# A change to a kernel

A Trainium2 kernel in Tile. Each change is traced through the code before it is run; then its result is given, and at the end why.

## The inputs

From the reference program:

~~~python
D_MODEL = 1024
BATCH = 1
SEQ = 1024
DEPTH = 1
CHUNK = 64
Q_BLOCK = 128
HEAD_DIM = 64
N_HEADS_FOX = 8
N_HEADS_DSA = 8
IDX_HEADS = 8
IDX_DIM = 64
TOPK_MAX = 256
ROPE_THETA = 10000.0
N_GROUPS = 4
EXPERTS_PER_GROUP = 8
N_EXPERTS = N_GROUPS * EXPERTS_PER_GROUP
TOP_K_INNER = 2
D_EXPERT = 512
EPS = 1e-6
W_FOX = N_HEADS_FOX * HEAD_DIM
W_DSA = N_HEADS_DSA * HEAD_DIM
IN_SPLITS = (W_FOX, W_FOX, W_FOX, N_HEADS_FOX,
             W_DSA, HEAD_DIM, HEAD_DIM,
             IDX_HEADS * IDX_DIM, IDX_DIM, IDX_HEADS,
             D_MODEL, D_MODEL)
IN_COLS = 3 * W_FOX + N_HEADS_FOX + W_DSA + 2 * HEAD_DIM + IDX_HEADS * IDX_DIM + IDX_DIM + IDX_HEADS + 2 * D_MODEL
kernel_name = 'streaming_hybrid_fox_dsa_hmoe_block'
~~~

The reference program's inputs, by name, type and shape:

~~~text
x: float32 [1, 1024, 1024]
c: float32 [1, 1024]
positions: int32 [1, 1024]
ada_w: float32 [1, 1024, 6144]
ada_b: float32 [1, 6144]
norm1_g: float32 [1, 1024]
norm2_g: float32 [1, 1024]
w_in: float32 [1, 1024, 4816]
b_fgt: float32 [1, 8]
b_gate: float32 [1, 2048]
qn_fox: float32 [1, 64]
kn_fox: float32 [1, 64]
qn_dsa: float32 [1, 64]
kn_dsa: float32 [1, 64]
w_proj_fox: float32 [1, 512, 1024]
w_proj_dsa: float32 [1, 512, 1024]
w_out: float32 [1, 1024, 1024]
router_w_grp: float32 [1, 1024, 4]
router_b_grp: float32 [1, 4]
router_w_exp: float32 [1, 1024, 32]
router_b_exp: float32 [1, 32]
exp_w1: float32 [1, 32, 1024, 512]
exp_w3: float32 [1, 32, 1024, 512]
exp_w2: float32 [1, 32, 512, 1024]
~~~

## The kernel

This version passes the check below. Parts that the changes do not touch are left out, as marked.

~~~python
import math
from contextlib import ExitStack
import concourse.bass as bass
import concourse.tile as tile
from concourse import mybir
from concourse._compat import with_exitstack
import concourse._compat as _compat
def _quiet(msg, *args, **kwargs):
    pass
_compat.warn_once_per_call_stack = _quiet
_compat.log.warn_once_per_call_stack = _quiet
bass.log.warn_once_per_call_stack = _quiet
F32 = mybir.dt.float32
F32R = mybir.dt.float32r
BF = mybir.dt.bfloat16
F16 = mybir.dt.float16
I32 = mybir.dt.int32
U32 = mybir.dt.uint32
AF = mybir.ActivationFunctionType
OP = mybir.AluOpType
AX = mybir.AxisListType
PSUM = bass.MemoryType.PSUM
P = 128
T = 1024
D = 1024
NT = T // P
KD = D // P
HD = 64
H = 8
CH = 64
NE = 32
NG = 4
DE = 512
EPS = 1e-6
NEG = -1.0e30
LOW = -3.0e38
C_FQ, C_FK, C_FV, C_FL = 0, 512, 1024, 1536
# ... lines 38 to 43 stand in the diff
_TWO_PI = (6.28125, 0.0019340515136718750, 1.2556659146e-06)
@with_exitstack
def kernel_body(ctx, tc, x, c, positions, ada_w, ada_b, norm1_g, norm2_g, w_in, b_fgt, b_gate,
                      qn_fox, kn_fox, qn_dsa, kn_dsa, w_proj_fox, w_proj_dsa, w_out,
                      rw_grp, rb_grp, rw_exp, rb_exp, w1, w3, w2, out, dbg=None):
    nc = tc.nc
    V, A, G, PE = nc.vector, nc.scalar, nc.gpsimd, nc.tensor
    SY = nc.sync
    dbg = dbg or {}
# ... lines 53 to 62 left out
    class Feed:
# ... lines 64 to 68 left out
        def put(self, gen, delay=0):
            self.queue.append([self.u + delay, gen])
        def one(self, force=False):
            for it in sorted(self.queue, key=lambda it: it[0]) if force else self.queue:
                if it not in self.active and (force or it[0] <= self.u):
                    self.active.append(it)
# ... lines 75 to 88 left out
        def unit(self, ns):
# ... lines 90 to 94 left out
            while self.search and self.budget > 0:
                g = self.search.pop(0)
                ns = next(g, None)
                if ns is not None:
                    self.budget -= ns
                    self.search.append(g)
# ... lines 101 to 105 left out
        def drain_search(self):
            while self.search:
                g = self.search.pop(0)
                if next(g, None) is not None:
                    self.search.append(g)
    feed = Feed()
    def bc(ap, shape):
        return ap.to_broadcast(shape)
    def hi_lo(hi, lo, src, ea=A, eb=V):
        if ea is A:
            A.activation(hi, src, AF.Copy)
        else:
            ea.tensor_copy(hi, src)
        eb.tensor_tensor(lo, src, hi.bitcast(F32), op=OP.subtract)
    def mm3(ps, lh, ll, rh, rl, first, last):
        PE.matmul(ps, lh, rh, start=first, stop=False)
        PE.matmul(ps, lh, rl, start=False, stop=False)
        PE.matmul(ps, ll, rh, start=False, stop=last)
    def rsqrt(dst, src, tmp, scale, bias):
        V.tensor_scalar(tmp[0], src, scale, bias, op0=OP.mult, op1=OP.add)
        A.activation(tmp[1], tmp[0], AF.Ln)
        A.activation(dst, tmp[1], AF.Exp, scale=-0.5)
        V.scalar_tensor_tensor(tmp[1], dst, -0.5, tmp[0], op0=OP.mult, op1=OP.mult)
        V.tensor_tensor(tmp[1], tmp[1], dst, op=OP.mult)
        V.scalar_tensor_tensor(dst, tmp[1], 1.5, dst, op0=OP.add, op1=OP.mult)
    def col(ap, n):
        return ap.rearrange("o (j p) -> p (o j)", p=P)
    cp = ctx.enter_context(tc.tile_pool(name="consts", bufs=1))
    jp = cp.tile([P, P], I32, name="jp")
    G.iota(jp, pattern=[[1, P]], base=0, channel_multiplier=-1)
    ident = cp.tile([P, P], F32, name="ident")
    V.tensor_scalar(ident, jp, 0.0, None, op0=OP.is_equal)
    identb = cp.tile([P, P], BF, name="identb")
    V.tensor_copy(identb, ident)
    ones = cp.tile([P, P], F32, name="ones")
    V.memset(ones, 1.0)
    causal = cp.tile([P, P], BF, name="causal")
    V.tensor_scalar(causal, jp, 0.0, NEG, op0=OP.is_gt, op1=OP.mult)
    bgc = cp.tile([P, 16], F32, name="bgc")
    rfq = cp.tile([P, NT, H], F32, name="rfq")
    rdq = cp.tile([P, NT, H], F32, name="rdq")
    dr = ctx.enter_context(tc.tile_pool(name="dr", bufs=1, space=bass.MemoryType.DRAM))
    fq_d = dr.tile([T, 512], F32, name="fq_d")
    dq_d = dr.tile([T, 512], F32, name="dq_d")
    fsum_d = dr.tile([H, T], F32, name="fsum_d")
    h2_d = dr.tile([T, D], F32, name="h2_d")
    gate_d = dr.tile([2 * D, T], F32, name="gate_d")
    mf_d = dr.tile([D, T], F32, name="mf_d")
    mp = ctx.enter_context(tc.tile_pool(name="modp", bufs=1))
    cz = mp.tile([P, KD, 32], F32, name="cz")
    G.memset(cz, 0.0)
# ... lines 157 to 162 left out
    dkh = kvp.tile([P, T], F32R, name="dkh")
    dkl = kvp.tile([P, T], F32R, name="dkl")
# ... lines 165 to 167 left out
    hh = hp.tile([P, KD, T], F32R, name="hh")
    hl = hp.tile([P, KD, T], F32R, name="hl")
    sP = ExitStack()
    sA = ExitStack()
    sa = sA.enter_context(tc.tile_pool(name="sa", bufs=2))
    pt0 = sP.enter_context(tc.tile_pool(name="pt0", bufs=4, space=PSUM))
# ... lines 174 to 177 left out
    def load_x(i):
        if i < NT:
            xts[i] = sa.tile([P, D], F32, name="xt", bufs=NT)
            SY.dma_start(xts[i], x[i * P:(i + 1) * P, :])
    def load_ada(n):
        c0 = n % 2 * D + n // 2 * 256
        src = ada_w[:, c0:c0 + 256].rearrange("(k p) f -> p k f", p=P)
        if 3 <= n < 7:
            adas[n] = []
            for f in (slice(0, 4), slice(4, 8)):
                w = sa.tile([P, D], F32, name="xt", bufs=NT).rearrange("p (k f) -> p k f", k=4)
# ... lines 189 to 199 left out
    posi = sa.tile([P, NT], I32, name="posi", bufs=1)
# ... lines 201 to 203 left out
    SY.dma_start(bcol.rearrange("p a k -> p (a k)"), col(ada_b[:, 0:2 * D], 16))
# ... lines 205 to 213 left out
    def row_load(ap, n, name):
        t = cp.tile([P, n], F32, name=name)
        SY.dma_start(t, bass.AP(tensor=ap.tensor, offset=ap.offset, ap=[[0, P], [1, n]]))
        return t
    csig = sa.tile([P, KD], F32, name="csig", bufs=1)
    A.activation(csig, craw, AF.Exp, scale=-1.0)
    V.tensor_scalar(csig, csig, 1.0, None, op0=OP.add)
    V.reciprocal(csig, csig)
    V.tensor_tensor(cz[:, :, 0], craw, csig, op=OP.mult)
    def ada_cols(w, n, bias, dst, pool1, name1, pool2, name2, work):
        ps = pool1.tile([P, 512], F32, name=name1)
        for k in range(KD):
            q = k % 4
            PE.matmul(ps[q * 32:(q + 1) * 32, :n], cz[:, k, :], w[:, k, :], start=k < 4, stop=k >= 4)
        rows = work.tile([P, 512], F32, name="rows")
        A.activation(rows[:, :n], ps[:, :n], AF.Copy)
        yield
        ps2 = pool2.tile([P, 512], F32, name=name2)
        PE.matmul(ps2[:, :n], ones, rows[:, :n], start=True, stop=False)
        PE.matmul(ps2[:, :n], ones[0:1, :], bias, start=False, stop=True)
        A.activation(dst, ps2[:, :n], AF.Copy)
    xT = aq.tile([P, KD, T], F32, name="xT", bufs=1)
    def norm_x(i):
        xs_ = [xts.pop(i), xts.pop(i + 1)]
        st = sa.tile([P, 4, 2], F32, name="stA")
        for j, xt in enumerate(xs_):
            jx = sa.tile([P, D], BF, name="jx", bufs=1)
            A.activation(jx, xt, AF.Square, accum_out=st[:, 0, j:j + 1])
        yield
        rsqrt(st[:, 1], st[:, 0], (st[:, 2], st[:, 3]), 1.0 / D, EPS)
        V.tensor_scalar(xs_[0], xs_[0], st[:, 1, 0:1], None, op0=OP.mult)
        G.tensor_tensor(xs_[1], xs_[1], bc(st[:, 1, 1:2], [P, D]), op=OP.mult)
        yield
        tps = []
        for j, xt in enumerate(xs_):
            for g in range(2):
                tp = pt0.tile([P, 4, P], F32, name="tp0")
                for q in range(4):
                    k = g * 4 + q
                    PE.transpose(tp[:, q, :], xt[:, k * P:(k + 1) * P], ident)
                tps.append(tp)
        load_ada(3 + i // 2)
        for j in range(2):
            t = slice((i + j) * P, (i + j + 1) * P)
# ... lines 258 to 275 left out
    def rope_tables():
        inv = sa.tile([P, 32], F32, name="inv", bufs=1)
        for j in range(32):
            G.memset(inv[:, j:j + 1], float(_INV_FREQ[j]))
# ... lines 280 to 282 left out
        V.tensor_tensor(ang, bc(posf[:, :, None], [P, NT, 32]), bc(inv[:, None, :], [P, NT, 32]), op=OP.mult)
        nf = sa.tile([P, NT, 32], F32, name="nf", bufs=1)
        ni = sa.tile([P, NT, 32], I32, name="ni", bufs=1)
        V.tensor_scalar(nf, ang, 1.0 / (2 * math.pi), None, op0=OP.mult)
# ... lines 287 to 292 left out
        V.tensor_scalar(ang, ang, math.pi / 2, None, op0=OP.add)
        V.tensor_scalar(sin, ang, math.pi, -2 * math.pi, op0=OP.is_gt, op1=OP.mult)
        V.tensor_tensor(ang, ang, sin, op=OP.add)
# ... lines 296 to 303 left out
    def products(k):
        for i in range(NT):
            t = slice(i * P, (i + 1) * P)
            mm3(ps0[i // 2][:, i % 2, :208], hh[:, k, t], hl[:, k, t], w0h[:, k], w0l[:, k],
                k == 0 and i % 2 == 0, k == KD - 1 and i % 2 == 1)
    def shift_scale(m):
        rows = []
        for n in (2 * m, 2 * m + 1):
            w = adas.pop(n)
            pa = pt0.tile([P, 4, P], F32, name="tp0")
# ... lines 314 to 318 left out
            rows.append(sa.tile([P, 2, P], F32, name="rows"))
# ... lines 320 to 337 left out
    rows = shift_scale(0)
# ... lines 339 to 341 left out
    rows = shift_scale(1)
# ... lines 343 to 345 left out
    rows = shift_scale(2)
# ... lines 347 to 349 left out
    rows = shift_scale(3)
# ... lines 351 to 355 left out
    V.tensor_tensor(knf, knf, qnf, op=OP.mult)
# ... lines 357 to 417 left out
    ptb = pB.enter_context(tc.tile_pool(name="ptB", bufs=2, space=PSUM))
    psx = pB.enter_context(tc.tile_pool(name="psB", bufs=3, space=PSUM))
    def tokens(c0, post, tiles=range(NT)):
        tiles = list(tiles)
# ... lines 422 to 436 left out
        bufs = 1 if name == "t1" else 2
        feed.take(name, bufs)
        return wk.tile([P, H, HD], F32, name=name, bufs=bufs)
    def rope(dst, src, n, i=None, eng=G):
# ... lines 441 to 451 left out
        V.tensor_tensor(d4, s4, c4, op=OP.mult)
# ... lines 453 to 456 left out
    def dup_keys(src, dh, dl, lag):
        sps = []
        for g in range(6):
# ... lines 460 to 469 left out
            if g > 0 and g < 5:
                sp = sps[g - 1]
                tp = ptb.tile([P, 2, 2, P], F32, name="tpB")
# ... lines 473 to 488 left out
    def misc_rest():
# ... lines 490 to 503 left out
        yield from rope(kr, kw, NT, eng=V)
# ... lines 505 to 513 left out
        V.tensor_tensor(ft, fl, ft, op=OP.min)
        A.activation(ft, ft, AF.Exp)
        A.activation(ft, ft, AF.Ln, bias=1.0)
        V.scalar_tensor_tensor(fl, fl, 0.0, ft, op0=OP.min, op1=OP.subtract)
# ... lines 518 to 520 left out
        for g in range(2):
            tp = ptb.tile([P, 4, P], F32, name="tpB")
# ... lines 523 to 531 left out
    xs = sX.enter_context(tc.tile_pool(name="xs", bufs=1, side="right"))
# ... lines 533 to 536 left out
    def turned_heads(src, stack, dst):
# ... lines 538 to 543 left out
        for g in range(2):
            tp = ptb.tile([P, 4, P], F32, name="tpB")
# ... lines 546 to 593 left out
    def select(tiles):
# ... lines 595 to 597 left out
        cnt = xs.tile([P, m], F32, name="cnt_", bufs=2)
# ... lines 599 to 631 left out
    def spread(gen):
        def post(i, ps):
            g = gen(i, ps)
            feed.put(g, next(g) or 0)
        return post
# ... lines 637 to 644 left out
        V.tensor_reduce(dst, sq, axis=AX.X, op=OP.add)
# ... lines 646 to 678 left out
    def gate_chunk(j, after=None):
# ... lines 680 to 765 left out
    def last_gates(q):
# ... lines 767 to 773 left out
        if q == 2:
            feed.drain()
            box.append(fox_turn(units[0], ptb.tile([P, 2, 2, P], F32, name="tpB"),
# ... lines 777 to 787 left out
        live = [[0.0, n, g, max(1.0, float(tot))] for n, (g, tot) in enumerate(streams)]
# ... lines 789 to 851 left out
    wf = fw.enter_context(tc.tile_pool(name="wkF", bufs=2, side="right"))
    psS = fw.enter_context(tc.tile_pool(name="psF", bufs=2, space=PSUM))
    psT = fw.enter_context(tc.tile_pool(name="ptF", bufs=3, space=PSUM))
# ... lines 855 to 889 left out
    def fox_values(u):
# ... lines 891 to 895 left out
        def values():
            j0, nj, pt_, done = ready.pop(0)
            clock.until(lambda: done)
            for j in range(nj):
                for e in range(2):
                    h = 2 * p + e
                    PE.matmul(pv[e * HD:(e + 1) * HD, :], vf[:, j0 + j, h * HD:(h + 1) * HD], pt_[:, j, e],
                              start=j0 + j == 0, stop=j0 + j == b)
            return 268 * nj
        for j0 in range(0, b + 1, 2):
            nj = min(2, b + 1 - j0)
            tp = psT.tile([P, 2, 2, P], F32, name="tpf")
            for j in range(nj):
                for e in range(2):
                    PE.transpose(tp[:, j, e, :], z[e][:, (j0 + j) * P:(j0 + j + 1) * P], ident)
            pt_ = wf.tile([P, 2, 2, P], F32, name="PTf", bufs=4)
            done = []
            evac(pt_[:, :nj], tp[:, :nj], done)
            ready.append((j0, nj, pt_, done))
# ... lines 915 to 919 left out
        t = slice(b * P, (b + 1) * P)
        hi_lo(ofh[:, p, t], ofl[:, p, t], pv, A, V)
    def proj_weights(w, dc, pool, split):
        cs = slice(dc * P, (dc + 1) * P)
# ... lines 924 to 931 left out
        hi_lo(h, l, r, A, G)
# ... lines 933 to 935 left out
    for s_ in range(len(units) + LAG):
        streams = []
        if s_ < len(units):
# ... lines 939 to 941 left out
            streams.append((fox_scores(u, units[s_ + 1] if s_ + 1 < len(units) else None), (u[1] + 1) * 218 + 540))
        if s_ == len(units) - 2:
            pw = {dc: proj_weights(w_proj_fox, dc, pwp, False) for dc in range(2)}
        if s_ >= LAG:
            u = units[s_ - LAG]
            streams.append((fox_values(u), (u[1] + 1) * 482))
# ... lines 948 to 951 left out
    def gate_load(wf, n, dc, t2):
        gt = wf.tile([P, 512], F32, name="gt", bufs=3)
        SY.dma_start(gt, gate_d[n * D + dc * P:n * D + (dc + 1) * P, t2 * 512:(t2 + 1) * 512])
# ... lines 955 to 957 left out
    psT = sD.enter_context(tc.tile_pool(name="ptS", bufs=2, space=PSUM))
    psV = sD.enter_context(tc.tile_pool(name="pvS", bufs=1, space=PSUM))
    psA = sD.enter_context(tc.tile_pool(name="paS", bufs=1, space=PSUM))
    def dsa_q(b):
        q = dl.tile([P, H, HD], F32, name="qd")
        SY.dma_start(q, dq_d[b * P:(b + 1) * P, :])
        V.tensor_tensor(q, q, bc(rdq[:, b, :, None], [P, H, HD]), op=OP.mult)
        st = dl.tile([P, H, 2, HD], F32, name="std")
        hi_lo(st[:, :, 0].bitcast(F32R), st[:, :, 1].bitcast(F32R), q, A, G)
        return st
    def dsa_turn(st):
        qT = dl.tile([P, H, P], F32R, name="qTd")
        for g in range(2):
            tp = psT.tile([P, 4, P], F32, name="tpd")
            for j in range(4):
                PE.transpose(tp[:, j, :], st[:, g * 4 + j], ident)
            A.activation(qT[:, g * 4:g * 4 + 4], tp, AF.Copy)
        return qT
    fw = ExitStack()
    wf = fw.enter_context(tc.tile_pool(name="wkP", bufs=2, side="right"))
    psM = fw.enter_context(tc.tile_pool(name="psP", bufs=4, space=PSUM))
    qs, turned = {}, {}
    for dc in range(KD):
        h, l = pw.pop(dc)
        gts = [gate_load(wf, 0, dc, t2) for t2 in range(2)]
        for t2 in range(2):
            t = slice(t2 * 512, (t2 + 1) * 512)
# ... lines 985 to 987 left out
            pr = wf.tile([P, 512], F32, name="pr")
            V.tensor_tensor(pr, ps, gts[t2], op=OP.mult)
            A.dma_start(mf_d[dc * P:(dc + 1) * P, t], pr)
# ... lines 991 to 994 left out
        if dc == 6:
            turned[0] = dsa_turn(qs.pop(0))
    fw.close()
    oSt.close()
    gmp = ctx.enter_context(tc.tile_pool(name="gmp", bufs=1, side="right"))
    gm = gmp.tile([P, 4 * D], F32, name="gm")
    oSt = ExitStack()
    odp = oSt.enter_context(tc.tile_pool(name="odT", bufs=1, side="right"))
    odh = odp.tile([P, 4, T], F32R, name="odh")
    odl = odp.tile([P, 4, T], F32R, name="odl")
    pwp = oSt.enter_context(tc.tile_pool(name="pwD", bufs=2, side="right"))
    fw = ExitStack()
    wf = fw.enter_context(tc.tile_pool(name="wkS", bufs=2, side="right"))
    psS = fw.enter_context(tc.tile_pool(name="psS", bufs=2, space=PSUM))
    def ada_rest(js):
        for j in js:
            w = wf.tile([P, KD, 256], F32, name="adw")
            c0 = 2 * D + j * 256
# ... lines 1013 to 1016 left out
            for _ in ada_cols(w, 256, br, gm[:, j * 256:(j + 1) * 256], psA, "pa", psA, "pa", wf):
                yield 1
            yield 1
    def dsa_scores(b):
# ... lines 1021 to 1023 left out
        qT = turned.pop(b)
        zs[b] = []
        for h in range(H):
            ps = psS.tile([P, T], F32, name="psd")
            for c0 in range(0, n, 512):
                w = min(512, n - c0)
                PE.matmul(ps[:, c0:c0 + w], qT[:, h], dkh[:, c0:c0 + w], start=True, stop=False)
                PE.matmul(ps[:, c0:c0 + w], qT[:, h], dkl[:, c0:c0 + w], start=False, stop=True)
# ... lines 1032 to 1034 left out
            if h == 5 and b + 1 < NT:
                turned[b + 1] = dsa_turn(qs.pop(b + 1))
                yield 860
    def dsa_values(b):
        z = zs.pop(b)
# ... lines 1040 to 1042 left out
        def values():
            j, pts, done = ready.pop(0)
            clock.until(lambda: len(done) == 2)
            for g in range(2):
                PE.matmul(pv[g * HD:(g + 1) * HD, :], dvt[:, j], pts[g], start=j == 0, stop=j == b)
            return 908
        for j in range(b + 1):
            pts, done = [], []
            for g in range(2):
                tp = psT.tile([P, 4, P], F32, name="tpd")
                for e in range(4):
                    PE.transpose(tp[:, e, :], z[g * 4 + e][:, j * P:(j + 1) * P], ident)
                pt_ = wf.tile([P, 4, P], F32, name="PTd", bufs=4)
                evac(pt_, tp, done)
                pts.append(pt_)
                yield 428
            ready.append((j, pts, done))
# ... lines 1060 to 1063 left out
        t = slice(b * P, (b + 1) * P)
        hi_lo(odh[:, :, t], odl[:, :, t], pv.rearrange("p (e t) -> p e t", e=4), A, V)
    for s_ in range(NT + 1):
        streams = []
        if s_ < NT:
            g = dsa_scores(s_)
            streams.append((g, (s_ + 1) * 109 * (H - 2) + 860))
            for _ in range(2 * (1 if s_ < 4 else 2)):
                clock.tick(next(g))
        if s_ > 0:
            streams.append((dsa_values(s_ - 1), s_ * 1764))
            streams.append((ada_rest((2 * s_ - 2, 2 * s_ - 1)), 6))
# ... lines 1076 to 1079 left out
    dump("gm", gm)
# ... lines 1081 to 1083 left out
    bp = ctx.enter_context(tc.tile_pool(name="blocks", bufs=RAWB))
    def block():
        return bp.tile([P, KD, P], F32, name="block")
    rtp2 = ctx.enter_context(tc.tile_pool(name="route", bufs=1))
# ... lines 1088 to 1092 left out
    wf = fw.enter_context(tc.tile_pool(name="wkM", bufs=2, side="right"))
# ... lines 1094 to 1096 left out
    def scaled_out(k):
        r = wr.tile([P, D], F32, name="wor")
        SY.dma_start(r, w_out[k * P:(k + 1) * P, :])
        G.tensor_tensor(r, r, gm[:, 0:D], op=OP.mult)
        raw_out[k] = r
    def split_out(k, pool):
        wos.append((pool.tile([P, D], F32R, name="woh"), pool.tile([P, D], F32R, name="wol")))
        hi_lo(*wos[k], raw_out.pop(k), A, V)
    mhs, mls = [], []
    for i in range(NT):
        mhs.append(block().bitcast(F32R))
        mls.append(block().bitcast(F32R))
    for dc in range(KD):
        h, l = pw.pop(dc)
        gts = []
        for t2 in range(2):
# ... lines 1113 to 1115 left out
            gts.append((gt, mf))
        for t2 in range(2):
            t = slice(t2 * 512, (t2 + 1) * 512)
# ... lines 1119 to 1124 left out
            for j in range(4):
                i = t2 * 4 + j
                hi_lo(mhs[i][:, dc], mls[i][:, dc], mf[:, j * P:(j + 1) * P], A, V if j % 2 else G)
# ... lines 1128 to 1134 left out
    wf = ho.enter_context(tc.tile_pool(name="wkO", bufs=2, side="right"))
# ... lines 1136 to 1139 left out
    psT = ho.enter_context(tc.tile_pool(name="ptO", bufs=2, space=PSUM))
    psR = ho.enter_context(tc.tile_pool(name="psR", bufs=2, space=PSUM))
    gn = wf.tile([P, D], F32, name="gn", bufs=1)
    A.dma_start(gn, bass.AP(tensor=norm2_g.tensor, offset=norm2_g.offset, ap=[[0, P], [1, D]]))
    V.scalar_tensor_tensor(gm[:, 2 * D:3 * D], gm[:, 2 * D:3 * D], 1.0, gn, op0=OP.add, op1=OP.mult)
# ... lines 1145 to 1147 left out
    rb = wf.tile([NG + NE, 1], F32, name="rb", bufs=1)
    A.dma_start(rb[0:NG], rb_grp.rearrange("o n -> n o"))
    A.dma_start(rb[NG:], rb_exp.rearrange("o n -> n o"))
    rev = cp.tile([P, NG + NE], F32, name="rev")
    G.iota(rev, pattern=[[-1, NG + NE]], base=64, channel_multiplier=0, allow_small_or_imprecise_dtypes=True)
    strict = cp.tile([P, P], BF, name="strict")
    V.tensor_scalar(strict, jp, 0.0, None, op0=OP.is_gt)
    onesb = cp.tile([P, P], BF, name="onesb")
    V.memset(onesb, 1.0)
# ... lines 1157 to 1169 stand in the diff
        m2 = wf.tile([P, 1], F32, name="m2")
        V.tensor_reduce(m2, tmp, axis=AX.X, op=OP.max)
        V.tensor_scalar(oh, tmp, m2, None, op0=OP.is_equal)
    def route(i, lg):
        sm = wf.tile([P, 8], F32, name="smr")
        gmax, gsum, e1, e2, ex, den = (sm[:, j:j + 1] for j in range(6))
        tmp = wf.tile([P, NE], F32, name="rtmp")
        go = wf.tile([P, NG], F32, name="go")
        V.tensor_reduce(gmax, lg[:, :NG], axis=AX.X, op=OP.max)
        first_max(go, lg[:, :NG], gmax, tmp[:, :NG], rev[:, :NG])
        V.tensor_scalar(tmp[:, :NG], lg[:, :NG], gmax, None, op0=OP.subtract)
# ... lines 1181 to 1183 left out
        V.tensor_tensor(el.rearrange("p (g j) -> p g j", g=NG), lg[:, NG:].rearrange("p (g j) -> p g j", g=NG),
                        bc(go[:, :, None], [P, NG, NE // NG]), op=OP.add)
        o1 = wf.tile([P, NE], F32, name="o1")
        o2 = wf.tile([P, NE], F32, name="o2")
        V.tensor_reduce(e1, el, axis=AX.X, op=OP.max)
        first_max(o1, el, e1, tmp, rev[:, :NE])
        V.scalar_tensor_tensor(el, o1, 2 * NEG, el, op0=OP.mult, op1=OP.add)
        V.tensor_reduce(e2, el, axis=AX.X, op=OP.max)
        first_max(o2, el, e2, tmp, rev[:, :NE])
        V.tensor_tensor(ex, e2, e1, op=OP.subtract)
        A.activation(ex, ex, AF.Exp)
        V.scalar_tensor_tensor(den, ex, 1.0, gsum, op0=OP.add, op1=OP.mult)
        V.reciprocal(den, den)
        V.tensor_tensor(ex, ex, den, op=OP.mult)
        V.tensor_tensor(member[:, i], o1, o2, op=OP.add)
        V.tensor_scalar(o2, o2, ex, None, op0=OP.mult)
        V.scalar_tensor_tensor(o1, o1, den, o2, op0=OP.mult, op1=OP.add)
        for part in range(3):
            V.tensor_copy(pay[:, i, :, 2 + part], o1)
            if part < 2:
                V.tensor_tensor(o1, o1, pay[:, i, :, 2 + part], op=OP.subtract)
        yield 9000
# ... lines 1206 to 1219 stand in the diff
        e, w, q = pieces[state["nd"]]
        r = block()
        r = r.rearrange("p k f -> p (k f)")
        if w < 2:
            src = (w1, w3)[w][e, q * 256:(q + 1) * 256, :].rearrange("(k p) f -> p k f", p=P)
            SY.dma_start(r.rearrange("p (k f) -> p k f", k=2), src)
        else:
            SY.dma_start(r, w2[e, q * P:(q + 1) * P, :])
        raws[state["nd"]] = r
        state["nd"] += 1
    def finish_tile(i, ps, xt):
        t = slice(i * P, (i + 1) * P)
        yield 0
        V.tensor_tensor(xt, ps, xt, op=OP.add)
# ... lines 1234 to 1236 left out
        hx = wf.tile([P, D], F32, name="hx")
        A.activation(hx, xt, AF.Square, accum_out=sm[:, 0:1])
        yield 1200
        rsqrt(sm[:, 1:2], sm[:, 0:1], (sm[:, 2:3], sm[:, 3:4]), 1.0 / D, EPS)
        V.scalar_tensor_tensor(hx, xt, sm[:, 1:2], gm[:, 2 * D:3 * D], op0=OP.mult, op1=OP.mult)
        G.tensor_tensor(hx, hx, gm[:, D:2 * D], op=OP.add)
        A.dma_start(h2_d[t, :], hx)
        yield 7500
        hT2 = wf.tile([P, KD, P], F32, name="hT2", bufs=1)
        for g in range(2):
            tp = psT.tile([P, 4, P], F32, name="tpo")
            for j in range(4):
                k = g * 4 + j
                PE.transpose(tp[:, j, :], hx[:, k * P:(k + 1) * P], ident)
            A.activation(hT2[:, g * 4:g * 4 + 4], tp, AF.Copy)
        yield 1200
        pl = psR.tile([P, P], F32, name="pl")
        for k in range(KD):
            PE.matmul(pl[:NG + NE, :], rw[:, k], hT2[:, k], start=k == 0, stop=k == KD - 1)
# ... lines 1256 to 1259 left out
        PE.transpose(pl[:, :NG + NE], lt, ident[:NG + NE, :NG + NE])
# ... lines 1261 to 1264 left out
    def out_tile(i, ps):
        for n in range(2):
            f = slice(n * 512, (n + 1) * 512)
# ... lines 1268 to 1271 left out
    def load_xt(i):
        if i < NT:
            xts[i] = wf.tile([P, D], F32, name="xt2")
# ... lines 1275 to 1277 left out
    for i in range(NT):
        ps = psO.tile([P, D], F32, name="pso")
# ... lines 1280 to 1284 left out
    clock.flush()
    if "h2" in dbg:
        hb = wf.tile([P, NT, D // 4], F32, name="hb", bufs=1)
        for q in range(4):
            SY.dma_start(hb, h2_d[:, q * 256:(q + 1) * 256].rearrange("(t p) f -> p t f", p=P))
            SY.dma_start(dbg["h2"][:, q * 256:(q + 1) * 256].rearrange("(t p) f -> p t f", p=P), hb)
    cnt = rtp2.tile([P, NE], F32, name="cnt")
    pr = psR.tile([P, P], F32, name="pl")
    for j in range(NT):
# ... lines 1294 to 1312 stand in the diff
    psT = mo.enter_context(tc.tile_pool(name="ptE", bufs=2, space=PSUM))
    psA = mo.enter_context(tc.tile_pool(name="paE", bufs=3, space=PSUM))
    psY = mo.enter_context(tc.tile_pool(name="pyE", bufs=1, space=PSUM))
    psI = mo.enter_context(tc.tile_pool(name="piE", bufs=1, space=PSUM))
    def piece_convert():
        n = state["nc"]
        while state["nd"] < len(pieces) and state["nd"] < n + RAWB:
            piece_dma()
        r = raws.pop(n)
        h = cve.tile([P, 1024], F32R, name="eh")
        l = cve.tile([P, 1024], F32R, name="el_")
        hi_lo(h, l, r, A, G if n % 3 == 1 else V)
        parts[pieces[n]] = (h, l)
        state["nc"] += 1
    order = {key: n for n, key in enumerate(pieces)}
    def need(key):
        n = order[key]
        while state["nc"] <= min(n + AHEAD, len(pieces) - 1):
# ... lines 1331 to 1365 stand in the diff
        for q in range(4):
            h, l = need((e, w, q))
            for kk in range(2):
                k = q * 2 + kk
                f = slice(kk * 512, (kk + 1) * 512)
                mm3(ps, gh[:, k], gl[:, k], h[:, f], l[:, f], k == 0, k == KD - 1)
        return ps
    def swiglu(pa, pb):
        sa_ = wm.tile([P, 512], F32, name="sl")
        A.activation(sa_, pa, AF.Silu)
        hd = wm.tile([P, 512], F32, name="hd")
        V.tensor_tensor(hd, sa_, pb, op=OP.mult)
        return hd
    def hidden(hd):
        tp = psT.tile([P, 4, P], F32, name="tpe")
        for j in range(4):
            PE.transpose(tp[:, j, :], hd[:, j * P:(j + 1) * P], ident)
        th = wm.tile([P, 4, P], F32R, name="th")
        tl = wm.tile([P, 4, P], F32R, name="tl")
        hi_lo(th, tl, tp, A, V)
        return th, tl
    def down(e, th, tl):
        py = psY.tile([P, D], F32, name="py")
        for q in range(4):
            h, l = need((e, 2, q))
            for n in range(2):
# ... lines 1392 to 1457 stand in the diff
                SY.dma_start(w1t, w1[bass.ds(e, 1), :, :].rearrange("o (k p) f -> p (o k) f", p=P))
# ... lines 1459 to 1477 stand in the diff
                    for j in range(4):
                        k = g * 4 + j
                        PE.transpose(tp[:, j, :], hg[:, k * P:(k + 1) * P], ident)
                    V.tensor_copy(ht[:, g * 4:g * 4 + 4], tp)
                pab = []
                for w in (w1t, w3t):
                    ps = pg_.tile([P, 512], F32, name="pabg", bufs=2)
                    for k in range(KD):
                        PE.matmul(ps, ht[:, k], w[:, k], start=k == 0, stop=k == KD - 1)
                    pab.append(ps)
                hd = wg.tile([P, 512], F32, name="hdg")
                A.activation(hd, pab[0], AF.Silu)
                V.tensor_tensor(hd, hd, pab[1], op=OP.mult)
                tp = pg_.tile([P, 4, P], F32, name="tpg")
                for j in range(4):
                    PE.transpose(tp[:, j, :], hd[:, j * P:(j + 1) * P], ident)
                th = wg.tile([P, 4, P], F32, name="thg")
                V.tensor_copy(th, tp)
                py = pg_.tile([P, D], F32, name="pyg")
                for n in range(2):
                    for q in range(4):
# ... lines 1499 to 1514 stand in the diff
def kernel(**inputs):
    import numpy as _np
    import concourse.bacc as _bacc
    from concourse.bass_utils import run_bass_kernel_spmd as _run
    nc = _bacc.Bacc("TRN2", target_bir_lowering=False, num_devices=1)
    arrays, args = {}, []
    for name in _INS:
        a = _np.ascontiguousarray(inputs[name])
        arrays[f"in_{name}"] = a
        args.append(nc.dram_tensor(f"in_{name}", a.shape, mybir.dt.from_np(a.dtype), kind="ExternalInput").ap())
    args.append(nc.dram_tensor("out_0", (1, T, D), F32, kind="ExternalOutput").ap())
# ... lines 1526 to 1529 left out
~~~

## The check

Each version is built for the chip and then run in the instruction-level simulator with its race detector on. The run must end, and the outputs must be finite and agree with the reference within bounds. A version can fail by a data race, a semaphore race, a deadlock, NaN or inf, wrong values, a read of memory that it has not written, or a refusal by the build. The simulator fills memory that was never written with NaN and refuses most reads of bytes that still belong to an earlier tile. Tile gives a tile its slot at its first write; tiles of one tag take their slots in the order in which the code first writes them, while other ready work may be reordered; a deadlock over slots is found when the kernel is built.

## Change 1, to the kernel above

~~~diff
--- before.py
+++ after.py
@@ -38,6 +38,7 @@
 C_DQ, C_DK, C_DV = 1544, 2056, 2120
 C_IQ, C_IK, C_IW = 2184, 2696, 2760
 C_GF, C_GD = 2768, 3792
+FAR, NONE = 4096, 32
 RAWB, CONVB, AHEAD = 16, 7, 4
 NK, NRAW, LATE = 10, 4, 3
 _INV_FREQ = [10000.0 ** (-j / 32) for j in range(32)]
@@ -1157,13 +1158,13 @@
     member = rtp2.tile([P, NT, NE], BF, name="member")
     rank = rtp2.tile([P, NT, NE], F32, name="rank")
     pay = rtp2.tile([P, NT, NE, 5], BF, name="pay")
-    tcol = rtp2.tile([P, NT], F32, name="tcol")
-    G.iota(tcol, pattern=[[-P, NT]], base=P - 1, channel_multiplier=-1, allow_small_or_imprecise_dtypes=True)
+    far = cp.tile([P, P], BF, name="far")
+    V.tensor_scalar(far, ident, -float(FAR), None, op0=OP.mult)
     pidx = rtp2.tile([P, 1], F32, name="pidx")
     G.iota(pidx, pattern=[[0, 1]], base=0, channel_multiplier=1, allow_small_or_imprecise_dtypes=True)
     V.tensor_copy(pay[:, :, :, 0], bc(pidx[:, :, None], [P, NT, NE]))
     for i in range(NT):
-        G.memset(pay[:, i, :, 1], float(i))
+        G.memset(pay[:, i, :, 1], float(i - NONE))
     def first_max(oh, v, mx, tmp, rv):
         V.tensor_scalar(tmp, v, mx, None, op0=OP.is_ge)
         V.tensor_tensor(tmp, tmp, rv, op=OP.mult)
@@ -1206,14 +1207,16 @@
         pr = psR.tile([P, P], F32, name="pl")
         for j in range(i):
             PE.matmul(pr[:, :NE], onesb, member[:, j], start=j == 0, stop=False)
-        PE.matmul(pr[:, :NE], strict, member[:, i], start=i == 0, stop=True)
-        V.tensor_copy(rank[:, i], pr[:, :NE])
+        PE.matmul(pr[:, :NE], strict, member[:, i], start=i == 0, stop=False)
+        PE.matmul(pr[:, :NE], far, member[:, i], start=False, stop=True)
+        V.tensor_scalar(rank[:, i], pr[:, :NE], float(FAR), None, op0=OP.add)
     pieces = []
-    for e in range(NE + 1):
-        if e < NE:
-            pieces += [(e, 0, q) for q in range(4)] + [(e, 1, q) for q in range(4)]
-        if e > 0:
-            pieces += [(e - 1, 2, q) for q in range(4)]
+    experts = [e + j * (NE // 2) for e in range(NE // 2) for j in range(2)]
+    for n in range(NE + 1):
+        if n < NE:
+            pieces += [(experts[n], w, q) for w in range(2) for q in range(4)]
+        if n > 0:
+            pieces += [(experts[n - 1], 2, q) for q in range(4)]
     state = dict(nd=0, nc=0)
     raws, parts = {}, {}
     def piece_dma():
@@ -1294,19 +1297,18 @@
         PE.matmul(pr[:, :NE], onesb, member[:, j], start=j == 0, stop=j == NT - 1)
     V.tensor_copy(cnt, pr[:, :NE])
     ho.close()
-    slot = rtp2.tile([P, NT, NE], F32, name="slot")
-    other = rtp2.tile([P, NT, NE], F32, name="other")
-    iot = rtp2.tile([P, P], F32, name="iot")
-    G.iota(iot, pattern=[[1, P]], base=0, channel_multiplier=0, allow_small_or_imprecise_dtypes=True)
-    def slots(dst, nm, rk, mem, fill, tc_b):
-        V.tensor_tensor(nm, rk, tc_b, op=OP.add)
-        V.tensor_tensor(dst, nm, fill, op=OP.is_ge)
-        V.scalar_tensor_tensor(nm, nm, 1.0, dst, op0=OP.add, op1=OP.mult)
-        V.tensor_scalar(nm, nm, -1.0, None, op0=OP.add)
-        V.tensor_tensor(dst, rk, nm, op=OP.subtract)
-        V.tensor_tensor(dst, dst, mem, op=OP.mult)
-        V.tensor_tensor(dst, dst, nm, op=OP.add)
-    slots(slot, other, rank, member, bc(cnt[:, None, :], [P, NT, NE]), bc(tcol[:, :, None], [P, NT, NE]))
+    NP = NE // 2
+    key = [rtp2.tile([P, P], F32, name=f"key{j}") for j in range(2)]
+    G.iota(key[0], pattern=[[1, P]], base=0, channel_multiplier=0, allow_small_or_imprecise_dtypes=True)
+    G.iota(key[1][:, :64], pattern=[[1, 64]], base=0, channel_multiplier=0, allow_small_or_imprecise_dtypes=True)
+    G.iota(key[1][:, 64:], pattern=[[-1, 64]], base=127, channel_multiplier=0, allow_small_or_imprecise_dtypes=True)
+    room = rtp2.tile([P, NE], F32, name="room")
+    V.memset(room[:, :NP], float(P))
+    V.tensor_scalar(room[:, NP:], cnt[:, :NP], -1.0, 192.0, op0=OP.mult, op1=OP.add)
+    V.tensor_scalar(room[:, NP:], room[:, NP:], 128.0, 64.0, op0=OP.min, op1=OP.max)
+    rk2 = rtp2.tile([P, NT, NP], F32, name="rk2")
+    V.tensor_tensor(rk2, rank[:, :, NP:], bc(room[:, None, NP:], [P, NT, NP]), op=OP.is_ge)
+    V.scalar_tensor_tensor(rk2, rk2, float(FAR), rank[:, :, NP:], op0=OP.mult, op1=OP.add)
     mo = ExitStack()
     wm = mo.enter_context(tc.tile_pool(name="wkE", bufs=2))
     cve = mo.enter_context(tc.tile_pool(name="cvE", bufs=CONVB))
@@ -1331,35 +1333,61 @@
             piece_convert()
         return parts.pop(key)
     out_rows = out
-    def onehot(slot_e):
-        oh = wm.tile([P, NT, P], BF, name="oh")
-        V.tensor_tensor(oh, bc(iot[:, None, :], [P, NT, P]), bc(slot_e, [P, NT, P]), op=OP.is_equal)
-        return oh
-    def tokens_of(oh, pay_e):
-        pi = psI.tile([P, 8], F32, name="pinfo")
+    def onehot(p):
+        ohs = []
+        for j, rk in enumerate((rank[:, :, p:p + 1], rk2[:, :, p:p + 1])):
+            oh = wm.tile([P, NT, P], BF, name=f"oh{j}", bufs=1)
+            V.tensor_tensor(oh, bc(key[j][:, None, :], [P, NT, P]), bc(rk, [P, NT, P]), op=OP.is_equal)
+            ohs.append(oh)
+        return ohs
+    def info_of(oh, pay_e, pi):
         for i in range(NT):
-            PE.matmul(pi[:, :5], oh[:, i], pay_e(i), start=i == 0, stop=i == NT - 1)
-        inf = wm.tile([P, 8], F32, name="inf", bufs=5)
-        V.tensor_copy(inf[:, :5], pi[:, :5])
-        ix = wm.tile([P, 1], I32, name="ix", bufs=5)
-        V.scalar_tensor_tensor(ix, inf[:, 1:2], float(P), inf[:, 0:1], op0=OP.mult, op1=OP.add)
-        V.tensor_tensor(inf[:, 5:6], inf[:, 2:3], inf[:, 3:4], op=OP.add)
-        V.tensor_tensor(inf[:, 5:6], inf[:, 5:6], inf[:, 4:5], op=OP.add)
-        return ix, inf[:, 5:6]
-    def gather(ix):
-        hg = wm.tile([P, D], F32, name="hg", bufs=3)
-        G.indirect_dma_start(out=hg, out_offset=None, in_=h2_d,
-                             in_offset=bass.IndirectOffsetOnAxis(ap=ix[:, :1], axis=0))
-        return hg
-    def spread(hg):
-        gh = wm.tile([P, KD, P], F32R, name="gh")
-        gl = wm.tile([P, KD, P], F32R, name="gl")
+            PE.matmul(pi, oh[:, i], pay_e(i), start=i == 0, stop=i == NT - 1)
+    def places(inf, ix, r):
+        V.scalar_tensor_tensor(inf[r, 5:6], inf[r, 1:2], float(P), inf[r, 0:1], op0=OP.mult, op1=OP.add)
+        V.tensor_scalar(ix[r, 0:1], inf[r, 5:6], float(NONE * P), None, op0=OP.add)
+        V.tensor_scalar(ix[r, 1:2], inf[r, 5:6], float(NONE * P), float(T - 1), op0=OP.add, op1=OP.min)
+    def weight(inf):
+        V.tensor_tensor(inf[:, 6:7], inf[:, 2:3], inf[:, 3:4], op=OP.add)
+        V.tensor_tensor(inf[:, 6:7], inf[:, 6:7], inf[:, 4:5], op=OP.add)
+        return inf[:, 6:7]
+    def tokens_of(p, ohs):
+        inf = [wm.tile([P, 8], F32, name=f"inf{j}", bufs=3) for j in range(2)]
+        ix = [wm.tile([P, 2], I32, name=f"ix{j}", bufs=3) for j in range(2)]
+        pi = psI.tile([P, 2, 8], F32, name="pinfo")
+        for j in range(2):
+            info_of(ohs[j], lambda i: pay[:, i, p + j * NP, :], pi[:, j, :5])
+        for j in range(2):
+            V.tensor_copy(inf[j][:, :5], pi[:, j, :5])
+        V.tensor_tensor(inf[0][64:, 0:2], inf[0][64:, 0:2], inf[1][64:, 0:2], op=OP.add)
+        places(inf[0], ix[0], slice(0, P))
+        places(inf[1], ix[1], slice(0, 64))
+        return ix, [weight(inf[j]) for j in range(2)]
+    def gather(dst, ix):
+        G.indirect_dma_start(out=dst, out_offset=None, in_=h2_d,
+                             in_offset=bass.IndirectOffsetOnAxis(ap=ix, axis=0))
+    def gather_pair(ix):
+        hx = wm.tile([P, D], F32, name="hg0", bufs=1)
+        gather(hx, ix[0][:, 1:2])
+        hy = wm.tile([P, D], F32, name="hg1", bufs=1)
+        gather(hy[:64], ix[1][:64, 1:2])
+        return hx, hy
+    def spread(hx, hy):
+        gh = wm.tile([P, KD, 256], F32R, name="gh", bufs=1)
+        gl = wm.tile([P, KD, 256], F32R, name="gl", bufs=1)
         for g in range(2):
+            f = slice(g * 4, g * 4 + 4)
             tp = psT.tile([P, 4, P], F32, name="tpe")
             for j in range(4):
                 k = g * 4 + j
-                PE.transpose(tp[:, j, :], hg[:, k * P:(k + 1) * P], ident)
-            hi_lo(gh[:, g * 4:g * 4 + 4], gl[:, g * 4:g * 4 + 4], tp, A, V)
+                PE.transpose(tp[:, j, :], hx[:, k * P:(k + 1) * P], ident)
+            hi_lo(gh[:, f, :P], gl[:, f, :P], tp, A, V)
+        tp = psT.tile([P, 4, P], F32, name="tpe").rearrange("p a (b c) -> p (a b) c", b=2)
+        for k in range(KD):
+            PE.transpose(tp[:, k], hy[:64, k * P:(k + 1) * P], ident[:64, :64])
+        hi_lo(gh[:, :, P:192], gl[:, :, P:192], tp, A, V)
+        for g in (gh, gl):
+            G.tensor_copy(g[:, :, 192:], g[:, :, 64:P])
         return gh, gl
     def up(e, w, gh, gl):
         ps = psA.tile([P, 512], F32, name="pab")
@@ -1392,66 +1420,74 @@
                 f = slice(n * 512, (n + 1) * 512)
                 mm3(py[:, f], th[:, q], tl[:, q], h[:, f], l[:, f], q == 0, q == 3)
         return py
-    def emit(py, w, ix):
-        ys = wm.tile([P, D], F32, name="ys")
+    def scatter(ix, ys):
+        G.indirect_dma_start(out=out_rows, out_offset=bass.IndirectOffsetOnAxis(ap=ix, axis=0), in_=ys,
+                             in_offset=None, compute_op=OP.add, bounds_check=T - 1, oob_is_err=False)
+    def weighed(py, w, name):
+        ys = wm.tile([P, D], F32, name=name, bufs=1)
         V.scalar_tensor_tensor(ys, py, w, gm[:, 3 * D:4 * D], op0=OP.mult, op1=OP.mult)
-        G.indirect_dma_start(out=out_rows, out_offset=bass.IndirectOffsetOnAxis(ap=ix[:, :1], axis=0),
-                             in_=ys, in_offset=None, compute_op=OP.add, bounds_check=T - 1, oob_is_err=False)
-    hots, info, rows, hT3 = {}, {}, {}, {}
-    def stage(e):
-        if e + 1 < NE:
-            hots[e + 1] = onehot(slot[:, :, e + 1:e + 2])
-        if 0 <= e < NE:
-            info[e] = tokens_of(hots.pop(e), lambda i: pay[:, i, e, :])
-            rows[e] = gather(info[e][0])
-    for e in range(-1, 3):
-        stage(e)
-    hT3[0] = spread(rows.pop(0))
+        return ys
+    hots, info, rows, sides, ysum = {}, {}, {}, {}, None
+    def stage(p):
+        if p < NP:
+            info[p] = tokens_of(p, hots.pop(p))
+            rows[p] = gather_pair(info[p][0])
+        if p + 1 < NP:
+            hots[p + 1] = onehot(p + 1)
+    def spread_pair(p):
+        gs = spread(*rows.pop(p))
+        for j in range(2):
+            sides[2 * p + j] = [g[:, :, j * P:(j + 1) * P] for g in gs]
+    hots[0] = onehot(0)
+    stage(0)
+    spread_pair(0)
     hd = None
-    for e in range(NE + 1):
-        if e < NE:
-            pa = up(e, 0, *hT3[e])
-        if e > 0:
+    for n in range(NE + 1):
+        p, j = divmod(n, 2)
+        if n < NE:
+            pa = up(experts[n], 0, *sides[n])
+        if n > 0:
             tt = hidden(hd)
-        if e < NE:
-            pb = up(e, 1, *hT3.pop(e))
-            stage(e + 3)
-            if e + 1 < NE:
-                hT3[e + 1] = spread(rows.pop(e + 1))
-        if e > 0:
-            py = down(e - 1, *tt)
-            ix, w = info.pop(e - 1)
-            emit(py, w, ix)
-        if e < NE:
+        if n < NE:
+            pb = up(experts[n], 1, *sides.pop(n))
+            if j == 0:
+                stage(p + 1)
+            elif p + 1 < NP:
+                spread_pair(p + 1)
+        if n > 0:
+            py = down(experts[n - 1], *tt)
+            if j == 1:
+                ysum = weighed(py, info[p][1][0], "ys0")
+            else:
+                ix, w = info.pop(p - 1)
+                ys = weighed(py, w[1], "ys1")
+                V.tensor_tensor(ysum[64:], ysum[64:], ys[64:], op=OP.add)
+                scatter(ix[0][:, 0:1], ysum)
+                scatter(ix[1][:64, 0:1], ys[:64])
+        if n < NE:
             hd = swiglu(pa, pb)
     mo.close()
+    rest = rtp2.tile([P, NE], F32, name="rest")
+    V.tensor_tensor(rest, cnt, room, op=OP.subtract)
     cnti = rtp2.tile([P, NE + 1], I32, name="cnti")
-    V.tensor_copy(cnti[:, :NE], cnt)
+    V.tensor_copy(cnti[:, :NE], rest)
     cmx = rtp2.tile([P, 1], F32, name="cmx")
-    V.tensor_reduce(cmx, cnt, axis=AX.X, op=OP.max)
+    V.tensor_reduce(cmx, rest, axis=AX.X, op=OP.max)
     V.tensor_copy(cnti[:, NE:], cmx)
     def more(r):
         go = ExitStack()
         wg = go.enter_context(tc.tile_pool(name=f"wkG{r}", bufs=1))
         pg_ = go.enter_context(tc.tile_pool(name=f"pgG{r}", bufs=1, space=PSUM))
         with tc.For_i(0, NE, 1) as e:
-            ce = nc.values_load(cnti[0:1, bass.ds(e, 1)], min_val=0, max_val=T)
+            ce = nc.values_load(cnti[0:1, bass.ds(e, 1)], min_val=-T, max_val=T)
             with tc.If(ce > r * P):
                 rk = wg.tile([P, NT, 1], F32, name="rk")
-                mb = wg.tile([P, NT, 1], F32, name="mb")
                 py_ = wg.tile([P, NT, 1, 5], BF, name="pyl")
-                fill = wg.tile([P, 1], F32, name="fill")
+                low = wg.tile([P, 1], F32, name="low")
                 V.tensor_copy(rk, rank[:, :, bass.ds(e, 1)])
-                V.tensor_copy(mb, member[:, :, bass.ds(e, 1)])
                 V.tensor_copy(py_, pay[:, :, bass.ds(e, 1), :])
-                V.tensor_copy(fill, cnt[:, bass.ds(e, 1)])
-                V.tensor_scalar(fill, fill, float(-r * P), float(P), op0=OP.add, op1=OP.min)
-                sl = wg.tile([P, NT, 1], F32, name="sl")
-                nm = wg.tile([P, NT, 1], F32, name="nm")
-                rr = wg.tile([P, NT, 1], F32, name="rr")
-                V.tensor_scalar(rr, rk, float(-r * P), None, op0=OP.add)
-                slots(sl, nm, rk, mb, bc(fill[:, :, None], [P, NT, 1]), tcol[:, :, None])
-                V.scalar_tensor_tensor(sl, mb, float(-r * P), sl, op0=OP.mult, op1=OP.add)
+                V.tensor_copy(low, room[:, bass.ds(e, 1)])
+                V.tensor_scalar(rk, rk, low, float(-r * P), op0=OP.subtract, op1=OP.add)
                 w1t = wg.tile([P, KD, DE], F32, name="w1t")
                 w3t = wg.tile([P, KD, DE], F32, name="w3t")
                 w2t = wg.tile([P, DE // P, D], F32, name="w2t")
@@ -1459,19 +1495,16 @@
                 SY.dma_start(w3t, w3[bass.ds(e, 1), :, :].rearrange("o (k p) f -> p (o k) f", p=P))
                 SY.dma_start(w2t, w2[bass.ds(e, 1), :, :].rearrange("o (k p) f -> p (o k) f", p=P))
                 oh = wg.tile([P, NT, P], BF, name="ohg")
-                V.tensor_tensor(oh, bc(iot[:, None, :], [P, NT, P]), bc(sl, [P, NT, P]), op=OP.is_equal)
+                V.tensor_tensor(oh, bc(key[0][:, None, :], [P, NT, P]), bc(rk, [P, NT, P]), op=OP.is_equal)
                 pi = pg_.tile([P, 8], F32, name="pig")
-                for i in range(NT):
-                    PE.matmul(pi[:, :5], oh[:, i], py_[:, i, 0, :], start=i == 0, stop=i == NT - 1)
+                info_of(oh, lambda i: py_[:, i, 0, :], pi[:, :5])
                 inf = wg.tile([P, 8], F32, name="infg")
+                ix = wg.tile([P, 2], I32, name="ixg")
                 V.tensor_copy(inf[:, :5], pi[:, :5])
-                ix = wg.tile([P, 1], I32, name="ixg")
-                V.scalar_tensor_tensor(ix, inf[:, 1:2], float(P), inf[:, 0:1], op0=OP.mult, op1=OP.add)
-                V.tensor_tensor(inf[:, 5:6], inf[:, 2:3], inf[:, 3:4], op=OP.add)
-                V.tensor_tensor(inf[:, 5:6], inf[:, 5:6], inf[:, 4:5], op=OP.add)
+                places(inf, ix, slice(0, P))
+                wt = weight(inf)
                 hg = wg.tile([P, D], F32, name="hgg")
-                G.indirect_dma_start(out=hg, out_offset=None, in_=h2_d,
-                                     in_offset=bass.IndirectOffsetOnAxis(ap=ix[:, :1], axis=0))
+                gather(hg, ix[:, 1:2])
                 ht = wg.tile([P, KD, P], F32, name="htg")
                 for g in range(2):
                     tp = pg_.tile([P, 4, P], F32, name="tpg")
@@ -1499,16 +1532,15 @@
                         PE.matmul(py[:, n * 512:(n + 1) * 512], th[:, q], w2t[:, q, n * 512:(n + 1) * 512],
                                   start=q == 0, stop=q == 3)
                 ys = wg.tile([P, D], F32, name="ysg")
-                V.scalar_tensor_tensor(ys, py, inf[:, 5:6], gm[:, 3 * D:4 * D], op0=OP.mult, op1=OP.mult)
-                G.indirect_dma_start(out=out_rows, out_offset=bass.IndirectOffsetOnAxis(ap=ix[:, :1], axis=0),
-                                     in_=ys, in_offset=None, compute_op=OP.add, bounds_check=T - 1, oob_is_err=False)
+                V.scalar_tensor_tensor(ys, py, wt, gm[:, 3 * D:4 * D], op0=OP.mult, op1=OP.mult)
+                scatter(ix[:, 0:1], ys)
         go.close()
-        if r < NT - 1:
+        if r + 1 < NT:
             with tc.If(top > (r + 1) * P):
                 more(r + 1)
-    top = nc.values_load(cnti[0:1, NE:NE + 1], min_val=0, max_val=T)
-    with tc.If(top > P):
-        more(1)
+    top = nc.values_load(cnti[0:1, NE:NE + 1], min_val=-T, max_val=T)
+    with tc.If(top > 0):
+        more(0)
 _INS = ['x', 'c', 'positions', 'ada_w', 'ada_b', 'norm1_g', 'norm2_g', 'w_in', 'b_fgt', 'b_gate',
         'qn_fox', 'kn_fox', 'qn_dsa', 'kn_dsa', 'w_proj_fox', 'w_proj_dsa', 'w_out',
         'router_w_grp', 'router_b_grp', 'router_w_exp', 'router_b_exp', 'exp_w1', 'exp_w3', 'exp_w2']
~~~

### Trace

1. Hunks in order.
- Constants: `FAR, NONE = 4096, 32`.
- Setup: `tcol` goes; `far` (bf16, `cp`) comes; payload column 1 becomes `i - NONE`.
- Rank: one more matmul into the `pl` bank, then an add of 4096.
- `pieces`: expert order 0, 16, 1, 17, and so on.
- Slots: `key`, `room`, `rk2` replace `slot`, `other`, `iot`.
- MoE helpers: tags `oh0/1`, `inf0/1`, `ix0/1`, `hg0/1`, `ys0/1`; `gh`/`gl` become 256 wide with one buffer; `pinfo` becomes [P,2,8].
- Main loop: works on pairs.
- `more(r)`: starts at r=0, with `rest` as the count and possibly negative loaded values.

2. Rank. For i=0, `strict` has start=True, stop=False, then `far` has start=False, stop=True. For i=3, the `onesb` matmul at j=0 starts, and the other two accumulate. `far` is -4096·I, exact in bf16, so a member gets rank-4096 and a non-member rank. After `V.tensor_scalar(... float(FAR) ...)` these become rank and rank+4096. All are exact integers in fp32. `far` is written once from `ident` before any routing reads it.

3. Do two experts of a pair collide in the 128 shared columns? Take cnt of the first as 100: `room` for the second is 192-100=92. `rk2` lifts ranks ≥92 by 4096. `key[1]` column 64+i holds 127-i, so rank 91 sits at i=36, column 100, and rank 64 at column 127. The first expert fills columns 0..99, so there is no overlap. With cnt=30, room is 128 and rank 127 lands at column 64, above 29. With cnt=150, room is 64, the second uses nothing above column 63 and the first keeps ranks 0..127. The clamp `OP.min, op1=OP.max` gives these values.

4. Index arithmetic. A filled slot gives 128·(i-32)+p, and `places` adds 4096, which yields the token. An empty slot gives 0+4096. Column 1 is clamped to 1023 for the gather; column 0 keeps 4096 for the scatter, which has `bounds_check=T - 1, oob_is_err=False`. Columns 64.. are merged by adding `inf[1][64:, 0:2]` into `inf[0]`; by step 3 at most one addend is nonzero. Both inputs start at partition 64, so no quadrant mismatch arises.

5. Could one scatter name a token twice? The Trainium skill's DMA page says a repeated index in an accumulate scatter keeps only one addend. `ix[0]` holds tokens of e and of e+16. With 8 experts per group those lie in groups g and g+2, and `go` picks a single group per token, so both chosen experts come from one group. Valid indices are unique; the repeated 4096 is out of bounds.

6. PSUM `pinfo`. Group j=0 runs i=0..7 to stop, then group j=1 begins with start=True in the same bank. That clears bits but not data, as the skill's PSUM page states, and the first group has already ended. The copies of columns :5 follow both groups in the code. `lambda i: pay[:, i, p + j * NP, :]` is consumed inside the same trip, so late binding of `j` does no harm.

7. Spread. `hx` gives two [P,4,P] banks into columns 0..127. The third `tpe` tile is viewed as [P,8,64] (strides 128 and 64 merge), 2 KiB, one bank. `PE.transpose(tp[:, k], hy[:64, ...], ident[:64, :64])` maps 64×128 to 128×64. `hi_lo` fills 128..191, and the GpSimd copies fill 192..255 from 64..127. Both sources are SBUF. The copied values were already rounded to float32r, so the copy preserves them. All 256 columns are written before `up` reads side 1. `hy[64:]` is never written and never read.

8. Weights. Side 0 computes all of `hx`; rows holding the second expert's tokens have weight 0 in `inf0`. `ysum[64:] += ys[64:]` supplies their product with the second's weight. `ys[:64]` goes out through `ix[1][:64]`, which `places(... slice(0, 64))` wrote. Empty slots read row 1023, finite, times 0.

9. Loop by hand. Prelude: `hots[0]`; `stage(0)` makes info 0, rows 0, hots 1; spread 0. n=0: up(0), up(0), `stage(1)`. n=1: expert 16, `spread_pair(1)`, down(0), `ysum` with `info[0]`. n=2: `stage(2)`, down(16), pop info 0, both scatters. n=31: no spread. n=32: p=16, j=0, `info.pop(15)`. Piece order is w1, w3, then the previous expert's w2, matching the `need` order.

10. Slots. `inf`/`ix` with three buffers: at n=2 infos 0, 1, 2 are live; info 3 comes at n=4, after info 0's last reader at n=2. `gh` with one buffer: the second pair is written after `up(..., *sides.pop(n))` for n=1, the last reader in program order. `hg0/1` are rewritten at n=2, after the transposes of n=1. `oh0/1` of p+1 come after `tokens_of(p)`. `ys0` at n=3 waits only for the scatter of n=2. No cycle appears.

11. Space. oh 4, hg 8, gh/gl 16, ys 8 make 36 KiB, against 4+12+16+8=40 before; `rtp2` also shrinks. No overflow comes from here.

12. Overflow path. `rk - low - 128r` puts ranks from `room` upward at 0..127; kept ranks go negative, and non-members stay above 3000 even for r=7. The largest rest is 1024-64=960, so r reaches 7, and `r + 1 < NT` allows it. Are negative loaded values safe? `min_val=-T` declares them, and rest ≥ -128. Even if a comparison took them as positive, the extra pass would match no slot of a finished expert and scatter nothing in bounds. How the loader treats a negative bound the Trainium skill does not say.

13. Scatters on `out` remain accumulating DMAs that Tile must order, two per pair now; those two hit disjoint rows (ranks <64 against the rest), while later pairs may hit the same rows and depend on tracked ordering of `out`.

14. No fault follows from the printed lines. The riskiest new access is the merged scatter with out-of-range indices, closed by `bounds_check=T - 1, oob_is_err=False` and by the group distance of 16; the negative `values_load` and the strided `ix[:, 1:2]` offsets carry a smaller residual risk. The forecast is a pass.

Verdict before the run: it passes the check (chance of passing: 79 in 100).

### Result

The version passed the check.

## Why change 1 passed

A near version deadlocked:

~~~text
DeadlockException: Deadlock detected!
Tile inf1_11089 (needed by I-11110, InstTensorCopy from kernel.py::1361) is waiting for a slot of tag 'inf1' (without tag= or offset=, a tile's tag is its name) of pool 'wkE' (bufs=2); all of that tag's slots are held by inf1_10546, inf1_10741.
Tile eh_11235 (needed by I-11237, InstActivation from kernel.py::117) is waiting for a slot of tag 'eh' (without tag= or offset=, a tile's tag is its name) of pool 'cvE' (bufs=7); all of that tag's slots are held by eh_11137, eh_11149, eh_11161, eh_11173, eh_11199, eh_11211, eh_11223.
[cut]
~~~

From that version to this one:

~~~diff
--- before.py
+++ after.py
@@ -1353,6 +1353,6 @@
         return inf[:, 6:7]
     def tokens_of(p, ohs):
-        inf = [wm.tile([P, 8], F32, name=f"inf{j}") for j in range(2)]
-        ix = [wm.tile([P, 2], I32, name=f"ix{j}") for j in range(2)]
+        inf = [wm.tile([P, 8], F32, name=f"inf{j}", bufs=3) for j in range(2)]
+        ix = [wm.tile([P, 2], I32, name=f"ix{j}", bufs=3) for j in range(2)]
         pi = psI.tile([P, 2, 8], F32, name="pinfo")
         for j in range(2):
~~~

The easiest place to break is the `inf`/`ix` tags in `tokens_of`. At even n = 2p+2 the loop calls `stage(p + 1)` with its new p. This writes the info of pair p+2 before the same trip reaches `info.pop(p - 1)`, `weighed(py, w[1], "ys1")` and the two scatters of pair p. Three pairs are therefore live at that write: p, p+1 and p+2. `bufs=3` on both lists holds exactly these.

The near version had no `bufs=` there, so the pool's `bufs=2` applied. Its message agrees: the copy into `inf1_11089` waits while `inf1_10546` and `inf1_10741` hold both slots. These are likely pairs p and p+1. `inf1` is the tag named first, plausibly because `inf[0]` has its last reader one trip earlier, in `weighed(py, info[p][1][0], "ys0")`, while `inf[1]` is read only after the next `down`. `eh_11235` waits with all seven `eh` slots held. `need` converts `AHEAD` = 4 pieces ahead, so the four pieces of that `down` are converted before `stage` runs, and the `eh` tiles named, all numbered after `inf1_11089`, are likely later pieces. The message is cut, so the link between the two waits is only likely. The deciding rule comes from the message and the tile slot rule: a tag's slots must cover every tile live when the next one is first written, where the readers that would free a slot can run only behind that write.

The trace in hindsight. One number is false: step 12 takes 960 as the largest rest and lets r reach 7. By step 5 the tokens of e and e+16 are disjoint, so the largest rest is 1024-128=896, which is not above 7·128, and r reaches at most 6; the code's bound `r + 1 < NT` still covers that. Step 10 decided it: "at n=2 infos 0, 1, 2 are live; info 3 comes at n=4". Recounted, `stage(2)` runs at n=2 and `info.pop(0)` follows in that trip, so `inf1` and both `ix` tags need three slots; `inf0` of pair 0 has its last reader at n=1. The step did not say that two would deadlock, and step 14 placed the greatest risk elsewhere, on the scatter. Step 5 partly rests on left-out lines in `route`, where `go` becomes the mask added into `el`. The pass settles, for the check, the negative `values_load` bounds and strided `ix` offsets of step 12 and 14, and the scatter ordering of step 13. It settles nothing about the chip (not run), and no run shown proves that the `more` passes ran.

To carry over. When a software-pipelined loop is regrouped into pairs, count for each tag the tiles still awaiting a later reader at the point where the next is first written, and compare that with the tag's `bufs`, including the pool default.
